# A change to a kernel

A Trainium2 kernel in raw Bass. Each change is traced through the code before it is run; then its result is given, and at the end why.

## The inputs

From the reference program:

~~~python
D_MODEL = 1024
BATCH = 1
SEQ = 1024
DEPTH = 1
DEC_BATCH = 8
DEC_SEQ = 4
PAST_LEN = 512
PAGE_SIZE = 128
N_BRANCH = 4
BRANCH_W = D_MODEL // 4
H_A = 4
HD_A = BRANCH_W // H_A
Q_BLOCK = 128
SB_BIAS_INIT = -8.0
H_B = 4
DK_B = BRANCH_W // H_B
DV_B = BRANCH_W // H_B
CHUNK_B = 64
W_C = BRANCH_W
H_C = 4
CONV_C = 4
RG_C = 8.0
W_D = BRANCH_W
POOL_WINDOWS = (2, 4, 8, 16)
POOL_G = len(POOL_WINDOWS)
POOL_HIST = max(POOL_WINDOWS) - 1
D_FF = 2816
CONV_F = 3
D_PLE = 256
EPS = 1e-6
IN_SIZES = (BRANCH_W,) * 10 + (N_BRANCH * D_MODEL,)
F32 = jnp.float32
kernel_name = 'hybrid_sb_hgrn2_rglru_pool_decoder_step'
~~~

The reference program's inputs, by name, type and shape:

~~~text
x_prompt: float32 [1, 1024, 1024]
x_sample: float32 [8, 4, 1024]
cache_k: float32 [1, 40, 128, 4, 64]
cache_v: float32 [1, 40, 128, 4, 64]
state_hgrn: float32 [1, 8, 4, 64, 64]
state_rglru_h: float32 [1, 8, 256]
state_rglru_conv: float32 [1, 8, 3, 256]
state_pool: float32 [1, 8, 15, 256]
state_ffn_conv: float32 [1, 8, 2, 5632]
page_table: int32 [8, 4]
p_prompt: float32 [1, 1, 1024, 256]
p_sample: float32 [1, 8, 4, 256]
norm_mix: float32 [1, 1024]
w_in: float32 [1, 1024, 6656]
q_norm: float32 [1, 64]
k_norm: float32 [1, 64]
sb_bias: float32 [1, 4]
lb_logits: float32 [1, 256]
hgrn_norm: float32 [1, 64]
conv_c_w: float32 [1, 4, 256]
conv_c_b: float32 [1, 256]
w_rg_a: float32 [1, 4, 64, 64]
b_rg_a: float32 [1, 256]
w_rg_x: float32 [1, 4, 64, 64]
b_rg_x: float32 [1, 256]
lam: float32 [1, 256]
w_pool: float32 [1, 4, 64, 64]
pool_scale: float32 [1, 256]
w_branch: float32 [1, 4, 256, 1024]
w_out: float32 [1, 1024, 1024]
norm_ffn: float32 [1, 1024]
w_up: float32 [1, 1024, 5632]
conv_f_w: float32 [1, 3, 5632]
conv_f_b: float32 [1, 5632]
w_down: float32 [1, 2816, 1024]
norm_ple: float32 [1, 1024]
w_ple_gate: float32 [1, 1024, 1024]
w_ple: float32 [1, 256, 1024]
~~~

## The kernel

This version passes the check below. Parts that the changes do not touch are left out, as marked.

~~~python
from contextlib import ExitStack
import numpy as np
import concourse.bass as bass
from concourse import mybir
F32 = mybir.dt.float32
F32R = mybir.dt.float32r
I32 = mybir.dt.int32
ALU = mybir.AluOpType
ACT = mybir.ActivationFunctionType
ds = bass.ds
P = 128
D = 1024
SEQ = 1024
DB, DL = 8, 4
NS = DB * DL
T = SEQ + NS
KD = D // P
# ... lines 18 to 29 left out
SPAN = T // 3
SPANS = tuple((g * SPAN, SPAN) for g in range(3))
HIST = 15
EXT = HIST + SEQ + DB * (HIST + DL)
XD, GC, GB, QA = range(8, 16, 2)
KA = XD
Z_COLS = (1792, 2304, 2048, 1024, 768, 1280, 1536, 512, 256, 0)
BRANCH_AT = (QA, GB, GC, XD)
MIX_POOL = 4
# ... lines 39 to 44 stand in the diff
LEVELS = (64, 32, 16, 8, 4, 2, 1)
NL = len(LEVELS) + 1
def table(*entries):
    at, n = {}, 0
    for name, width in entries:
# ... lines 50 to 52 left out
PAR, NPAR = table(("norm_mix", KD), ("norm_ffn", KD), ("norm_ple", KD), ("conv_c_w", 8), ("conv_c_b", 2),
                  ("b_rg_a", 2), ("b_rg_x", 2), ("lam", 2), ("pool_scale", 2), ("q_norm", 1), ("k_norm", 1),
                  ("hgrn_norm", 1), ("sb_head", NH), ("sb_row", 1))
CON, NCON = table(("ident", P), ("mean", P), ("headmean", P), ("bd", P), ("strict", P), ("notstrict", P),
# ... lines 57 to 89 left out
for s_ in range(ITEMS):
# ... lines 91 to 112 left out
        for ins in inss:
# ... lines 114 to 132 left out
def program(nc, a, o):
    with ExitStack() as ctx:
        def sb(name, shape, dt=F32):
            return ctx.enter_context(nc.sbuf_tensor(name, shape, dt))
        sems = {}
        def S(name):
            if name not in sems:
                sems[name] = ctx.enter_context(nc.semaphore(name))
            return sems[name]
# ... lines 142 to 150 left out
        BIG = sb("BIG", [P, 16 * T + NR])
# ... lines 152 to 154 left out
        Z = BIG[:, 0:16 * T].rearrange("p (c t) -> p c t", c=16)
        R0 = 16 * T
        ps = [ctx.enter_context(nc.psum_tensor(f"ps{s}", [P, 1536], F32)) for s in range(2)]
        pst = [ctx.enter_context(nc.psum_tensor(f"pst{s}", [P, 512], F32)) for s in range(2)]
# ... lines 159 to 161 left out
        def rounded(name, word, *shape):
            at = arena_at + 4 * (8 * T + word)
            return nc.alloc_sbuf_tensor_at(name, [P, *shape], F32R, offset=at, align_bytes=32)[:]
        def pc(name, j=0, n=1):
            return par[:, PAR[name] + j:PAR[name] + j + n]
        def cc(name, n=P, j=0, p=P):
            return con[0:p, CON[name] + j:CON[name] + j + n]
        class Region:
            def __init__(self, at=0):
                self.at = R0 + at
            def take(self, *shape):
# ... lines 173 to 177 left out
                assert self.at <= R0 + NR, self.at - R0
                names = "abcd"[:len(shape)]
                if len(shape) > 1:
                    v = v.rearrange(f"p ({' '.join(names)}) -> p {' '.join(names)}",
                                    **{x: s for x, s in zip(names, shape)})
# ... lines 183 to 191 stand in the diff
        wpool, chist, ch0, cext = r.take(2, P), r.take(2, DB, 3), r.take(2, DB), r.take(DB, 7)
        atts, bdec = r.take(2, NS), r.take(16)
        VT = Region().take(NCH + 1, 512)
        r = Region()
# ... lines 196 to 202 left out
        assert r.at <= R0 + RING_AT - 4 * T
        r = Region(RING_AT - 4 * T)
        FB = r.take(2, T)
        QB = r.take(2, T)
        XC = FB
# ... lines 208 to 214 left out
        assert r.at <= R0 + RING_AT - 4 * T
        bd_, bE = Z[:, XD, :], Z[:, XD + 1, :]
        KF, QF = Z[:, GC:GC + 2, :], Z[:, QA:QA + 2, :]
        kdt = BIG[:, GC * T:GC * T + (NCH + 1) * P].rearrange("p (c m) -> p c m", c=NCH + 1)
        turn = Z[:, QA:QA + 2, :]
# ... lines 220 to 226 left out
        never, notstrict = rounded("never", r.at, P), rounded("notstrict", r.at + P, P)
# ... lines 228 to 251 left out
        uraw = r.take(2, KD, P)
        Uh = rounded("Uh", r.at, 2, KD, P)
        Ul = rounded("Ul", r.at + 2 * KD * P, 2, KD, P)
        ACC = Region(r.at - R0 + 4 * KD * P).take(T)
        Hh, Hl = rounded("Hh", -8 * T, KD, T), rounded("Hl", 0, KD, T)
# ... lines 257 to 262 left out
        assert KD * T + (KD - 1) * T <= RING_AT
# ... lines 264 to 279 left out
        Gh, Gl = rounded("Gh", R0, 2, T), rounded("Gl", R0 + 2 * T, 2, T)
        Dh, Dl = rounded("Dh", R0 + 4 * T, 2, KD, P), rounded("Dl", R0 + 4 * T + 2 * KD * P, 2, KD, P)
# ... lines 282 to 286 left out
        def psb(b):
            return ps[b // 3][:, (b % 3) * 512:(b % 3) * 512 + SPAN] if b < 6 else pst[b - 6][:, 0:SPAN]
        def slab(s):
            return ps[s].rearrange("p (g t) -> p g t", g=3)[:, :, 0:SPAN]
        def spans(x):
            return (x.rearrange("p o (g t) -> p (o g) t", g=3) if len(x.shape) == 3 else
                    x.rearrange("p (g t) -> p g t", g=3))
        def mixed(k):
            return SIG[:, SIG_OF[3]] if k == 6 else MIX[:, k]
        def gate_slot(i):
            return 1 - i % 2
        def m_slot(i, u):
            return i % 2 if u >= EARLY or i == 0 else (u + i) % 2
# ... lines 300 to 313 stand in the diff
            sp.dma_start(ch0, a["ch0"]).then_inc(S("cd_in"), 16)
            sp.dma_start(wpool, a["wpool"]).then_inc(S("cd_in"), 16)
            sp.dma_start(masks[:], a["masks"]).then_inc(S("tables_in"), 16)
            sp.dma_start(smasks[:], a["smasks"]).then_inc(S("tables_in"), 16)
# ... lines 318 to 325 left out
            def out(name, src, idx=None):
                nonlocal outs
                dst = o[name] if idx is None else o[name][idx]
                sp.dma_start(dst, src).then_inc(S("stored"), 16)
                outs += 16
            def z_wait(user):
                sp.wait_ge(S(f"z_free{USERS.index(user) % 2}"), USERS.index(user) // 2 + 1)
            sp.wait_ge(S("xc_done"), 2)
# ... lines 334 to 341 stand in the diff
                sp.dma_start(o["pool_s"][i][:, :, 0:HIST - DL], a["phist"][i][:, :, DL:]).then_inc(S("stored"), 16)
                outs += 32
            out("pool_p", Z[:, XD:XD + 2, SEQ - HIST:SEQ])
            sp.wait_ge(S("stored"), outs)
            sp.sem_inc(S("raw_stored"), 1)
            z_wait("D0")
            z_wait("D1")
            sp.dma_start(spill[0], Z[:, XD:XD + 2, :]).then_inc(S("d_rows"), 16)
            sp.wait_ge(S("c_scanned"), 2)
            sp.wait_ge(S("c_out"), 2)
            sp.dma_start(spill[1], Z[:, GC:GC + 2, :]).then_inc(S("c_rows"), 16)
# ... lines 353 to 373 left out
            sp.dma_start(Z[:, KA:KA + 2, :], gates[0:2].rearrange("n p t -> p n t")).then_inc(S("zk_in0"), 16)
            sp.dma_start(Z[:, QA:QA + 2, :], gates[2:4].rearrange("n p t -> p n t")).then_inc(S("zk_in1"), 16)
# ... lines 376 to 394 left out
            def late_weights(i, v):
                src = a["wgl"][i, v] if isinstance(i, int) else a["wgl"][ds(i, 1), v].rearrange("o p k m -> (o p) k m")
                sp.dma_start(uraw[:, v % 2], src).then_inc(S(f"uw_in{v % 2}"), 16)
# ... lines 398 to 411 left out
            sp.dma_start(Z[:, XD:XD + 2, :], spill[0]).then_inc(S("d_rows"), 16)
            sp.wait_ge(S("page_used"), 2 * DB)
            sp.dma_start(Z[:, GC:GC + 2, :], spill[1]).then_inc(S("c_rows"), 16)
# ... lines 415 to 453 left out
            def tiles(r, src):
                for half in range(2):
# ... lines 456 to 459 left out
                    sp.dma_start(uraw[:, half], src(half)).then_inc(S(f"uw_in{half}"), 16)
# ... lines 461 to 469 left out
            for q in range(2):
                sp.dma_start(X[:, q, :], a["x"][q]).then_inc(S(f"x_in{q}"), 16)
            with sp.Fori(1, 4) as i:
                tiles(i, lambda half: outer("wo", i, half))
                for q in range(2):
                    sp.wait_ge(S(f"x_in{q}"), i * 16 + 16)
                    sp.dma_start(X[:, ds(i * 2 + q, 1), :], a["x"][ds(i * 2 + q, 1)].rearrange("o p t -> p o t"))\
                        .then_inc(S(f"x_in{q}"), 16)
# ... lines 478 to 501 left out
        def _(pe):
            def dense(out, w, rhs, kk, first=True, last=True):
                ins = None
                for k in range(kk):
                    for g, (t0, n) in enumerate(SPANS):
                        ins = nc.tensor.matmul(psb(3 * out + g), w[:, k], rhs[:, k, t0:t0 + n],
                                               start=first and k == 0, stop=last and k == kk - 1)
                return ins
            def whole(out, w, rhs, first=True, last=True):
                for g, (t0, n) in enumerate(SPANS):
                    ins = nc.tensor.matmul(psb(3 * out + g), w, rhs[:, t0:t0 + n], start=first, stop=last)
                return ins
            def fill(p, halves=(0, 1)):
# ... lines 515 to 520 left out
                for k in range(4 * halves[0], 4 * halves[-1] + 4):
                    for w, x in ((Uh, Hh), (Uh, Hl), (Ul, Hh)):
                        ins = nc.tensor.matmul(psb(fill_bank(p)), w[:, u % 2, k], x[:, k, part * PART:part * PART + PART],
                                               start=(k == 0 and w is Uh and x is Hh), stop=(k == KD - 1 and w is Ul))
                if 1 in halves:
                    ins.then_inc(S("gate_done"), 1)
            def dense3(out, w, x, kk, ready=None, between=None):
                for k in range(kk):
                    if ready == "mixed":
                        if k == MIX_POOL:
                            pe.wait_ge(S("mix_lo4"), 1)
                        else:
                            pe.wait_ge(S("mix_lo"), k + int(k < MIX_POOL))
                    elif ready is not None:
                        pe.wait_ge(S(ready[0]), ready[1] + k + 1)
                    for wp, xp in ((0, 0), (0, 1), (1, 0)):
                        for g, (t0, n) in enumerate(SPANS):
                            ins = nc.tensor.matmul(psb(3 * out + g), w[wp][:, k], x[xp][k][:, t0:t0 + n],
                                                   start=(k == 0 and wp == xp), stop=(k == kk - 1 and wp == 1))
                    if between is not None and k == between[0]:
                        between[1]()
                return ins
            def chunks(x):
# ... lines 544 to 564 stand in the diff
                return n % 2
# ... lines 566 to 572 stand in the diff
                whole(slot_of(user), w, x).then_inc(S("cd_done"), 1)
            def turned_v(n, x):
                for g in range(3):
                    m = 3 * n + g
                    if m >= 2:
                        pe.wait_ge(S("vt_free"), m - 1)
                    for c in range(4 * g, min(4 * g + 4, NCH + 1)):
                        w = P if c < NCH else NS
                        ins = nc.tensor.transpose(pst[m % 2][0:w, (c % 4) * P:(c % 4) * P + P], x[:, c * P:c * P + w],
# ... lines 582 to 588 stand in the diff
                        pe.wait_ge(S("w_lo"), s + 1)
                    for w, x in ((Uh, Hh), (Uh, Hl), (Ul, Hh)):
                        for g, (t0, n) in enumerate(SPANS):
                            ins = nc.tensor.matmul(psb(3 * s + g), w[:, s, k], x[:, k, t0:t0 + n],
                                                   start=(k == 0 and w is Uh and x is Hh),
# ... lines 594 to 599 stand in the diff
            for g in range(2):
                unit(f"C0{g}", wrg[:, 0, g], cX[:, 0], 1)
            block_z("FB0")
            block_z("FB1")
            for i in range(2):
                unit(f"D{i}", wpool[:, i], Z[:, XD + i], 3 + i)
# ... lines 606 to 619 left out
            for i in range(2):
                pe.wait_ge(S(f"z_free{i}"), USERS.index(f"VA{i}") // 2 + 1)
                turned_v(2 + i, turn[:, i])
            pe.wait_ge(S("vt_free"), 12)
            for i in range(2):
# ... lines 625 to 704 left out
                whole(1, cc("headmean"), bE).then_inc(S("b_ms"), 1)
# ... lines 706 to 907 left out
            whole(0, cc("mean"), nSS, last=False).then_inc(S("norm_sum"), 1)
            def last_square():
                pe.wait_ge(S("r_sq"), KD)
                whole(0, cc("mean"), nSQ7, first=False).then_inc(S("norm_sum"), 1)
# ... lines 912 to 931 left out
            def up(i, q, half):
                first = isinstance(i, int) and i == 0
                pe.wait_ge(S("w_lo"), i * 4 + (ULO + 2 * UP + 2 * q + half + 1))
                if first and q == 0:
                    if half == 0:
                        pe.wait_ge(S("r_added"), KD)
                    else:
                        pe.wait_ge(S("n1_ln"), 4)
# ... lines 940 to 988 left out
            def final_sums():
# ... lines 990 to 992 left out
                for g, (t0, n) in enumerate(SPANS):
                    if g == 2:
                        pe.wait_ge(S("n1_ln"), 5)
                    nc.tensor.matmul(pst[g % 2][:, 0:n], cc("mean"), dSS[:, t0:t0 + n], start=True, stop=False)
                    nc.tensor.matmul(pst[g % 2][:, 0:n], cc("mean"), dSQ[:, t0:t0 + n], start=False, stop=True)\
                        .then_inc(S("norm_sum"), 1)
            def embedding(i, q):
# ... lines 1000 to 1004 left out
                dense3(1, (Dh[:, :, q], Dl[:, :, q]), (chunks(Gh), chunks(Gl)), KP).then_inc(S(f"u_done{q}"), 1)
            def p_round(i):
                first = isinstance(i, int)
                for q in range(2):
# ... lines 1009 to 1014 left out
                    dense3(0, (Uh[:, q], Ul[:, q]), normed_x, KD, ("n2_h", KD) if first_block else None,
# ... lines 1016 to 1018 left out
        @block.scalar
        def _(act):
            link = Link(act, S("act_chain"))
            def rstd(src, dst):
# ... lines 1023 to 1035 stand in the diff
            act.wait_ge(S("n1_ln"), 3)
            nc.scalar.activation(RS, RS, ACT.Exp, scale=-0.5).then_inc(S("norm_rs"), 1)
# ... lines 1038 to 1048 stand in the diff
                nc.scalar.activation(spans(dst), slab(USERS.index(user) % 2), ACT.Copy)\
                    .then_inc(S(f"z_free{USERS.index(user) % 2}"), 1)
            def z_wait(user):
                act.wait_ge(S(f"z_free{USERS.index(user) % 2}"), USERS.index(user) // 2 + 1)
            def rates(i):
                if i:
                    act.wait_ge(S("c_scanned"), i)
                for g, (dst, bias) in enumerate(((cR, "b_rg_a"), (cI, "b_rg_x"))):
                    act.wait_ge(S("cd_done"), (1, 5)[i] + g)
                    nc.scalar.activation(spans(dst), slab(g), ACT.Sigmoid, bias=pc(bias, i)).then_inc(S(f"z_free{g}"), 1)
                for g in range(2):
                    z_wait(f"C{i}{g}")
            def decay(i):
                link(nc.scalar.activation(cA, cR, ACT.Exp, scale=small[:, 20 + i:21 + i]))
                nc.scalar.activation(cB, cA, ACT.Square).then_inc(S("c_a"), 1)
                nc.scalar.activation(cR, cR, ACT.Tanh, scale=small[:, 22 + i:23 + i]).then_inc(S("c_a"), 1)
# ... lines 1065 to 1067 left out
            def gelu(i):
                z_wait(f"GC{i}")
                nc.scalar.activation(Z[:, GC + i, :], Z[:, GC + i, :], ACT.Gelu_apprx_tanh).then_inc(S("c_gelu"), 1)
            def turned_v(n):
                for g in range(3):
                    m = 3 * n + g
                    act.wait_ge(S("vt_done"), m + 1)
                    j, t0, nt, w = (n + 2) % 4, 4 * g, (4, 4, 1)[g], (P, P, NS)[g]
                    nc.scalar.activation(VT[0:w, t0:t0 + nt, j * P:j * P + P],
                                         pst[m % 2][0:w, 0:nt * P].rearrange("p (c m) -> p c m", c=nt), ACT.Copy)\
                        .then_inc(S("vt_free"), 1)
            for i in range(2):
                z_out(f"XD{i}", Z[:, XD + i, :])
            for i in range(2):
                z_out(f"GC{i}", Z[:, GC + i, :])
# ... lines 1083 to 1090 left out
            for i in range(2):
                act.wait_ge(S("cd_done"), 3 + i)
                nc.scalar.activation(spans(Z[:, XD + i, :]), slab(i), ACT.Copy, scale=pc("pool_scale", i))\
                    .then_inc(S(f"z_free{i}"), 1)
# ... lines 1095 to 1107 left out
            def gate_out(p):
# ... lines 1109 to 1111 left out
                nc.scalar.activation(gstage[:, p % 2], psb(fill_bank(p)), ACT.Copy).then_inc(S("gate_out"), 1)
# ... lines 1113 to 1115 left out
            def before(i):
                f, q, g = FB[:, i], QB[:, i], Z[:, GB + i, :]
                if i == 0:
                    act.wait_ge(S("d_rows"), 16)
                    for user in ("FB0", "QB0", "GB0"):
                        z_wait(user)
                    for user in ("FB1", "QB1", "GB1"):
                        z_wait(user)
# ... lines 1124 to 1132 left out
                nc.scalar.activation(f, f, ACT.Sigmoid, scale=-1.0).then_inc(S("b_acts"), 1)
# ... lines 1134 to 1142 left out
                nc.scalar.activation(bE, bd_, ACT.Exp, scale=-1.0).then_inc(S("b_acts"), 1)
# ... lines 1144 to 1146 left out
            for i in range(2):
# ... lines 1148 to 1154 left out
                for g in range(3):
# ... lines 1156 to 1158 left out
                    nc.scalar.activation(kdt[0:m, 4 * g:4 * g + w // P, :].rearrange("p c m -> p (c m)"),
                                         pst[(3 * i + g) % 2][0:m, 0:w], ACT.Copy).then_inc(S("b_tfree"), 1)
                for p in parts(f"states{i}"):
                    gate_out(p)
                for l, m in enumerate(LEVELS):
# ... lines 1164 to 1171 left out
                    nc.scalar.activation(kv[:, :, 0, :], dv[:, :, 0, :], ACT.Exp, scale=-1.0).then_inc(S("b_exps"), 1)
# ... lines 1173 to 1180 left out
                nc.scalar.activation(bE[:, SEQ:T], pst[1][:, 0:NS], ACT.Square).then_inc(S("b_osq"), 1)
# ... lines 1182 to 1184 left out
                rstd(slab(1), bE).then_inc(S("b_rs"), 1)
            def a_rs(j):
# ... lines 1187 to 1189 left out
                rstd(slab(j % 2), nrs[j % 2]).then_inc(S("a_rs"), 1)
# ... lines 1191 to 1194 left out
            for j in range(4):
                if j >= 2:
                    act.wait_ge(S("a_ms"), j - 1)
                act.wait_ge(S(f"zk_in{j // 2}"), 32)
                nc.scalar.activation(nsq[j % 2], Z[:, order[j], :], ACT.Square).then_inc(S("a_sq"), 1)
# ... lines 1200 to 1203 left out
            nc.scalar.activation(spans(nrs[1]), slab(1), ACT.Ln, bias=epsc).then_inc(S("a_ln"), 1)
            act.wait_ge(S("a_ln"), 1)
            nc.scalar.activation(nrs[1], nrs[1], ACT.Exp, scale=-0.5).then_inc(S("a_rs"), 1)
# ... lines 1207 to 1226 left out
            def turned(s):
                n = head_of(s)
                for g in range(TURNS[s], TURNS[s + 1]):
# ... lines 1230 to 1238 left out
                    nc.scalar.activation(dst, src, ACT.Copy).then_inc(S("a_tfree"), 1)
            for s in range(ITEMS + 3):
# ... lines 1241 to 1246 left out
                if s - 2 == SCORES_AT[0]:
                    act.wait_ge(S("as_sc"), 1)
                    nc.scalar.activation(sc[:, 0:PAST], ps[1][:, 1024:1024 + PAST], ACT.Copy).then_inc(S("as_out"), 1)
# ... lines 1250 to 1258 left out
            def late_high(i, v):
                act.wait_ge(S(f"uw_in{v % 2}"), i * (16 * LATES[v % 2]) + 16 * (v // 2 + 2))
                nc.scalar.activation(Uh[:, v % 2], uraw[:, v % 2], ACT.Copy).then_inc(S("late_hi"), 1)
            def branch_high(i, q):
                act.wait_ge(S("mw_in"), i * 32 + (16 * q + 16))
                wait_prior(act, S("m_proj"), i * 8 - 4 if q == 0 else i * 8)
                nc.scalar.activation(mwh[:, q], mwb, ACT.Copy).then_inc(S("mw_hi"), 1)
            def row_high(u):
# ... lines 1267 to 1271 left out
                for r_ in range(2):
                    nc.scalar.activation(Bh[:, 2 * n + r_], Z[:, BRANCH_AT[n] + r_, :], ACT.Copy).then_inc(S("b_hi"), 1)
# ... lines 1274 to 1299 left out
            def tile_high(r, half):
                act.wait_ge(S(f"uw_in{half}"), r * 16 + 16 * (4 * LATES[half] + 2))
                nc.scalar.activation(Uh[:, half], uraw[:, half], ACT.Copy).then_inc(S("late_hi"), 1)
            for k in range(KD):
# ... lines 1304 to 1309 left out
                nc.scalar.activation(Hh[:, k], mixed(k), ACT.Copy).then_inc(S("mix_hi"), 1)
            def spread(c, scale, done):
                link(nc.scalar.activation(raw[:, c], X[:, c], ACT.Copy, scale=pc(scale, c)))
                if done == 0 and c == KD - 1:
                    act.wait_ge(S("norm_sum"), 4)
                nc.scalar.activation(nh(c), raw[:, c], ACT.Copy).then_inc(S("n_hi"), 1)
# ... lines 1316 to 1327 left out
            act.wait_ge(S("norm_sum"), 5)
            link(nc.scalar.activation(spans(nRS), slab(0), ACT.Ln, bias=epsc))
            act.sem_inc(S("n1_ln"), 1)
            nc.scalar.activation(nRS, nRS, ACT.Exp, scale=-0.5).then_inc(S("norm_rs"), 1)
            act.wait_ge(S("tables_in"), 64)
            def u_round(i, last=False):
# ... lines 1334 to 1336 left out
                for q in range(2):
                    for half in range(2):
# ... lines 1339 to 1350 left out
                        nc.scalar.activation(fo[:, :, 0:2], src[:, SEQ - 2:SEQ].rearrange("p (o e) -> p o e", o=1),
                                             ACT.Copy).then_inc(S(f"u_read{half}"), 1)
# ... lines 1353 to 1358 left out
                        if q == 1 and half == 0:
# ... lines 1360 to 1364 left out
                            else:
                                wait_prior(act, S("d_done"), i * PIECES)
                                nc.scalar.activation(Dh, draw, ACT.Copy).then_inc(S("d_hi"), 1)
# ... lines 1368 to 1383 left out
            nc.scalar.activation(Dh[:, :, FIRST_D:KD], draw[:, :, FIRST_D:KD], ACT.Copy).then_inc(S("d_hi"), 1)
# ... lines 1385 to 1392 left out
            for q in range(2):
                nc.scalar.activation(Dh[:, :, q:q + 1], draw[:, :, q:q + 1], ACT.Copy).then_inc(S("d_hi"), 1)
            act.wait_ge(S("pe_in"), 16)
            nc.scalar.activation(Gh, V, ACT.Copy).then_inc(S("mix_hi"), 1)
            for g, (t0, n) in enumerate(SPANS):
                act.wait_ge(S("norm_sum"), 6 + g)
                nc.scalar.activation(nRS[:, t0:t0 + n], pst[g % 2][:, 0:n], ACT.Ln, bias=epsc).then_inc(S("n1_ln"), 1)
            act.wait_ge(S("n1_ln"), 7)
            nc.scalar.activation(nRS, nRS, ACT.Exp, scale=-0.5).then_inc(S("norm_rs"), 1)
            def p_round(i, last=False):
                for q in range(2):
                    act.wait_ge(S("p_gate"), i * 2 + (q + 1))
                    if not last:
                        act.wait_ge(S(f"uw_in{q}"), i * 16 + 16 * (4 * LATES[q] + PLE + 3))
                        nc.scalar.activation(Uh[:, q], uraw[:, q], ACT.Copy).then_inc(S("late_hi"), 1)
                    act.wait_ge(S("p_gfree"), i * 2 + (q + 1))
                    nc.scalar.activation(sigp[:, q], sigp[:, q], ACT.Sigmoid).then_inc(S("p_sig"), 1)
                    if not last:
                        act.wait_ge(S(f"u_done{q}"), i + (PLE + 1))
                        src = draw[:, :, q + 2:q + 3] if isinstance(i, int) else draw[:, :, ds(i * 2 + (q + 2), 1)]
                        nc.scalar.activation(Dh[:, :, q:q + 1], src, ACT.Copy).then_inc(S("d_hi"), 1)
            rounds(act, 3, p_round)
            p_round(3, True)
        @block.vector
        def _(dve):
            v = nc.vector
# ... lines 1419 to 1443 stand in the diff
                if k < KD - 1:
                    h_norm(k + 1)
                h_low(k)
            for i in range(2):
                dve.wait_ge(S(f"z_free{i}"), 1)
                v.tensor_tensor(XC[:, i], XC[:, i], RS, ALU.mult).then_inc(S("xc_done"), 1)
            dve.wait_ge(S("c_exp"), 1)
            e_, s_, s2, p_ = small[:, 4:6], small[:, 6:8], small[:, 8:10], small[:, 10:12]
            link(v.tensor_scalar(p_, e_, 2.0, None, ALU.add))
            link(v.reciprocal(p_, p_))
            link(v.tensor_tensor(s_, e_, p_, ALU.mult))
            link(v.tensor_tensor(s2, s_, s_, ALU.mult))
# ... lines 1456 to 1459 left out
            link(v.tensor_tensor(p_, p_, s_, ALU.mult))
# ... lines 1461 to 1465 left out
            for i in range(2):
                dve.wait_ge(S("xc_done"), i + 1)
                x, y = XC[:, i], cX[:, i]
                w = [pc("conv_c_w", 2 * j + i) for j in range(4)]
# ... lines 1470 to 1472 left out
                link(v.tensor_scalar(y[:, 0:SEQ], x[:, 0:SEQ], w[3], pc("conv_c_b", i), ALU.mult, ALU.add),
                     v.tensor_scalar(ys, cext[:, :, 3:7], w[3], pc("conv_c_b", i), ALU.mult, ALU.add))
                for j in (2, 1, 0):
                    d = 3 - j
                    link(v.scalar_tensor_tensor(y[:, d:SEQ], x[:, 0:SEQ - d], w[j], y[:, d:SEQ], ALU.mult, ALU.add),
                         v.scalar_tensor_tensor(ys, cext[:, :, j:j + 4], w[j], ys, ALU.mult, ALU.add))
# ... lines 1479 to 1488 stand in the diff
                     v.tensor_copy(dEs[:, :, HIST:], x[:, SEQ:T].rearrange("p (b t) -> p b t", b=DB)))
                src, dst = dE, dF
                for w in ((1, 2), (1, 2, 4, 8))[i]:
                    top = w == (2, 8)[i]
# ... lines 1493 to 1500 left out
                link(v.tensor_tensor(src[:, HIST:2 * HIST], src[:, HIST:2 * HIST], cc("corr", HIST, i * HIST),
# ... lines 1502 to 1505 left out
                link(v.scalar_tensor_tensor(x[:, 0:SEQ], src[:, HIST:HIST + SEQ], cc("invw", 1, i), x[:, 0:SEQ],
                                            ALU.mult, ALU.subtract),
                     v.scalar_tensor_tensor(xs_, ss, cc("invw", 1, i), xs_, ALU.mult, ALU.subtract))
                dve.sem_inc(S("cd_ready"), 1)
                dve.sem_inc(S("pool_read"), 1)
            for i in range(2):
# ... lines 1512 to 1524 left out
                v.tensor_tensor(Z[:, GC + i, :], Z[:, GC + i, :], cX[:, i], ALU.mult).then_inc(S("c_out"), 1)
# ... lines 1526 to 1706 left out
            def mixed_low(k):
                dve.wait_ge(S("mix_hi"), k + 1)
                v.tensor_tensor(Ml[:, k], mixed(k), Hh[:, k].bitcast(F32), ALU.subtract).then_inc(S("mix_lo"), 1)
            def row_low(u):
                n = TURN_OF[u]
                for r_ in range(2):
                    dve.wait_ge(S("b_hi"), 2 * u + r_ + 1)
                    v.tensor_tensor(Bl[:, BRANCH_AT[n] - 8 + r_], Z[:, BRANCH_AT[n] + r_, :],
                                    Bh[:, 2 * n + r_].bitcast(F32), ALU.subtract).then_inc(S("b_lo"), 1)
            def m_round(i, last=False):
# ... lines 1717 to 1720 left out
                for u in range(8):
                    n = u % 4
                    if last and u == 7:
                        dve.wait_ge(S("uw_in0"), 16 * (4 * LATES[0] + 2))
                        dve.wait_ge(S("m_gate"), 4 * LATE)
                        v.tensor_copy(Uh[:, 0], uraw[:, 0]).then_inc(S("first_hi"), 1)
# ... lines 1727 to 1746 left out
            def low(c, done):
                dve.wait_ge(S("n_hi"), done + c + 1)
                v.tensor_tensor(Fl[:, c], raw[:, c], nh(c).bitcast(F32), ALU.subtract).then_inc(S("n2_h"), 1)
            for c in range(KD):
                q = c % 2
                dve.wait_ge(S(f"x_in{q}"), 16 * (c // 2) + 32)
                dve.wait_ge(S(f"u_done{q}"), c // 2 + 1)
                v.tensor_tensor(spans(X[:, c]), spans(X[:, c]), slab(q), ALU.add).then_inc(S("r_added"), 1)
# ... lines 1755 to 1762 left out
            def add_down(n):
                x = X[:, n // 3, (n % 3) * SPAN:(n % 3) * SPAN + SPAN]
                v.tensor_tensor(x, x, psb(DOWN_BANKS[n % 8]), ALU.add).then_inc(S("d_added"), 1)
            dve.wait_ge(S("tables_in"), 64)
            def u_round(i):
                first, last = isinstance(i, int) and i == 0, isinstance(i, int) and i == 10
                for q in range(2):
# ... lines 1770 to 1780 left out
                    for half in range(2):
# ... lines 1782 to 1793 left out
                        ys, xs = y[:, SEQ:T].rearrange("p (b t) -> p b t", b=DB), x[:, SEQ:T].rearrange("p (b t) -> p b t", b=DB)
# ... lines 1795 to 1838 left out
            def p_round(i):
                for q in range(2):
# ... lines 1841 to 1845 left out
                    v.tensor_tensor(spans(sigp[:, q]), slab(0), spans(nRS), ALU.mult).then_inc(S("p_gfree"), 1)
                    dve.wait_ge(S("p_sig"), i * 2 + (q + 1))
                    dve.wait_ge(S(f"u_done{q}"), i + (PLE + 1))
                    v.tensor_tensor(spans(sigp[:, q]), spans(sigp[:, q]), slab(1), ALU.mult).then_inc(S("p_efree"), 1)
# ... lines 1850 to 1855 left out
        def _(pool):
            def split(r_):
                s_ = r_ % 2
                if r_ < 2:
# ... lines 1860 to 1873 stand in the diff
                    src = a["wz"][r_ + 4] if r_ + 2 < ZB + QKS else a["wge"][r_ + 2 - ZB - QKS]
                    pool.dma_start(uraw[:, s_], src).then_inc(S(f"raw_in{s_}"), 16)
            for r_ in range(ZB + FILLS):
                split(r_)
            def first_late(v):
                pool.wait_ge(S(f"uw_in{v}"), 32)
                pool.wait_ge(S("gate_done"), 3 * (FILLS - 1 + v))
                nc.gpsimd.tensor_copy(Uh[:, v], uraw[:, v]).then_inc(S("w_hi"), 1)
                pool.wait_ge(S("w_hi"), SPLITS + v + 1)
                nc.gpsimd.tensor_tensor(Ul[:, v], uraw[:, v], Uh[:, v].bitcast(F32), ALU.subtract)\
                    .then_inc(S("w_lo"), 1)
            def late_low(n, v):
                pool.wait_ge(S("late_hi"), n - 2)
                nc.gpsimd.tensor_tensor(Ul[:, v % 2], uraw[:, v % 2], Uh[:, v % 2].bitcast(F32), ALU.subtract)\
# ... lines 1888 to 1890 left out
            def branch_low(i, q):
                pool.wait_ge(S("mw_hi"), i * 2 + (q + 1))
                nc.gpsimd.tensor_tensor(mwl[:, q], mwb, mwh[:, q].bitcast(F32), ALU.subtract).then_inc(S("mw_lo"), 1)
# ... lines 1894 to 1903 left out
            def tile_low(r, half):
# ... lines 1905 to 1908 left out
                nc.gpsimd.tensor_tensor(Ul[:, half], uraw[:, half], Uh[:, half].bitcast(F32), ALU.subtract)\
                    .then_inc(S("w_lo"), 1)
            def o_low(i):
                for half in range(2):
                    tile_low(i, half)
                    if isinstance(i, int) and half == 0:
                        pool.wait_ge(S("mix_hi"), MIX_POOL + 1)
                        nc.gpsimd.tensor_tensor(Ml[:, MIX_POOL], MIX[:, MIX_POOL], Hh[:, MIX_POOL].bitcast(F32),
                                                ALU.subtract).then_inc(S("mix_lo4"), 1)
            rounds(pool, UP + 1, o_low)
            def w_round(i, last=False):
# ... lines 1920 to 1924 left out
                if last:
                    nc.gpsimd.tensor_tensor(Dl[:, :, 0:FIRST_D], draw[:, :, 0:FIRST_D],
                                            Dh[:, :, 0:FIRST_D].bitcast(F32), ALU.subtract).then_inc(S("d_lo"), 1)
                    pool.wait_ge(S("split_hi"), NF - 1)
                    nc.gpsimd.tensor_tensor(Gl[:, 0], dSQ, Gh[:, 0].bitcast(F32), ALU.subtract).then_inc(S("d_lo"), 1)
# ... lines 1930 to 1933 left out
                else:
                    nc.gpsimd.tensor_tensor(Dl, draw, Dh.bitcast(F32), ALU.subtract).then_inc(S("d_lo"), 1)
# ... lines 1936 to 1939 left out
            def p_low(i):
# ... lines 1941 to 1946 left out
                if isinstance(i, int):
                    pool.wait_ge(S("mix_hi"), KD + 1)
                    nc.gpsimd.tensor_tensor(Gl, V, Gh.bitcast(F32), ALU.subtract).then_inc(S("g_ready"), 1)
# ... lines 1950 to 1993 left out
def kernel(**inputs):
# ... lines 1995 to 2006 left out
    wz = np.concatenate([w_in[:, c:c + 256] for c in Z_COLS], 1)
# ... lines 2008 to 2055 left out
    ins = {k[3:]: nc.dram_tensor(k, v.shape, mybir.dt.from_np(v.dtype), kind="ExternalInput").ap()
           for k, v in arrays.items()}
# ... lines 2058 to 2079 left out
~~~

## The check

Each version is built for the chip and then run in the instruction-level simulator with its race detector on. The run must end, and the outputs must be finite and agree with the reference within bounds. A version can fail by a data race, a semaphore race, a deadlock, NaN or inf, wrong values, a read of memory that it has not written, or a refusal by the build. The simulator fills memory that was never written with NaN and refuses most reads of bytes that still belong to an earlier tile.

## Change 1, to the kernel above

~~~diff
--- before.py
+++ after.py
@@ -39,6 +39,7 @@
 MIX_SEMS = ("zk_in0", "zk_in1", "c_rows")
 TURN_OF = (1, 2, 0, 3, 0, 1, 2, 3)
 SIG_OF = (0, 2, 1, 0, 2, 1, 2, 1)
+ZW_PIECES = ((0, 2), (2, 4), (4, 8))
 X_SEMS = (0, 1, 2, 3, 4, 4, 5, 5)
 X_COUNTS = (16, 16, 16, 16, 32, 32, 48, 48)
 NEVER = -1e30
@@ -183,9 +184,10 @@
                 return v
         RING_AT = 16096
         GST_AT = RING_AT + 6 * KD * P
-        Hu = Z[:, 0:KD, :]
         xs = Region().take(KD, T)
         zw = BIG[:, GB * T:GB * T + 2 * KD * P].rearrange("p (s k m) -> p s k m", s=2, k=KD)
+        zh, zl = rounded("zh", R0 + KD * T, 2, KD, P), rounded("zl", R0 + RING_AT - 2 * T, 2, KD, P)
+        gate_u = rounded("gate_u", R0 + RING_AT - 2 * T, 2, KD, P)
         SS, SQ, RS = Z[:, XD + 1, :], Z[:, GC:GC + 2, :], Z[:, QA, :]
         gstage = Region(GST_AT).take(2, PART)
         r = Region(GST_AT + 2 * PART)
@@ -300,14 +302,17 @@
         block = ctx.enter_context(nc.Block())
         @block.sync
         def _(sp):
-            sp.dma_start(zw[:, 0], a["wz"][0]).then_inc(S("zk_in0"), 16)
+            def z_weights(p):
+                k0, k1 = ZW_PIECES[p]
+                sp.dma_start(zw[:, :, k0:k1], a["wz"][0:2, :, k0:k1].rearrange("s p k m -> p s k m"))\
+                    .then_inc(S(("zk_in0", "zk_in1", "zw_in")[p]), 16)
             sp.dma_start(par[:], a["par"]).then_inc(S("params_in"), 16)
             for k in range(KD):
+                if k < len(ZW_PIECES):
+                    z_weights(k)
                 sp.dma_start(xs[:, k, :], a["x"][k]).then_inc(S(f"x_in{X_SEMS[k]}"), 16)
                 if k == KD - 3:
                     sp.dma_start(con[:], a["con"]).then_inc(S(f"x_in{X_SEMS[-1]}"), 16)
-                if k == 0:
-                    sp.dma_start(zw[:, 1], a["wz"][1]).then_inc(S("zk_in1"), 16)
             for r_ in range(2):
                 sp.dma_start(uraw[:, r_], a["wz"][2 + r_]).then_inc(S(f"uw_in{r_}"), 16)
             sp.dma_start(chist, a["chist"]).then_inc(S("cd_in"), 16)
@@ -334,8 +339,7 @@
             out("convc_p", XC[:, :, SEQ - 3:SEQ])
             for i in range(2):
                 out("convc_s", XC[:, i, SEQ:T].rearrange("p (b t) -> p b t", b=DB)[:, :, 1:4], i)
-            z_wait("XD0")
-            z_wait("XD1")
+            sp.wait_ge(S("xc_done"), 4)
             for i in range(2):
                 sp.dma_start(o["pool_s"][i][:, :, HIST - DL:], Z[:, XD + i, SEQ:T].rearrange("p (b t) -> p b t", b=DB))\
                     .then_inc(S("stored"), 16)
@@ -544,21 +548,29 @@
                 return [x[:, k] for k in range(x.shape[1])]
             normed_x = ([nh(k) for k in range(KD)], chunks(Fl))
             for k in range(KD):
-                if k == KD - 2:
-                    pe.wait_ge(S(f"x_in{X_SEMS[-1]}"), X_COUNTS[-1])
-                    pe.wait_ge(S("n1_ss"), 8)
+                if k in (0, 2, 4):
+                    pe.wait_ge(S("zw_lo"), k // 2 + 1)
+                pe.wait_ge(S("h_hi"), k + 1)
+                for w in (zh, zl):
+                    for s in range(2):
+                        for g, (t0, n) in enumerate(SPANS):
+                            nc.tensor.matmul(psb(3 * s + g), w[:, s, k], Hh[:, k, t0:t0 + n],
+                                             start=(k == 0 and w is zh), stop=False)
+                pe.wait_ge(S("h_lo"), k + 1)
+                for s in range(2):
                     for g, (t0, n) in enumerate(SPANS):
-                        if g == 2:
-                            pe.wait_ge(S("n1_ln"), 1)
-                        nc.tensor.matmul(pst[g % 2][:, 0:n], cc("mean"), SS[:, t0:t0 + n], start=True, stop=True)\
-                            .then_inc(S("norm_sum"), 1)
-                pe.wait_ge(S("n1_x"), k + 1)
-                for s in range(2):
-                    if k == 0:
-                        pe.wait_ge(S(f"zk_in{s}"), 16)
-                    ins = dense(s, zw[:, s, k:k + 1], Hu[:, k:k + 1], 1, k == 0, k == KD - 1)
-                    if s or k == KD - 1:
+                        ins = nc.tensor.matmul(psb(3 * s + g), zh[:, s, k], Hl[:, k, t0:t0 + n], start=False,
+                                               stop=(k == KD - 1))
+                    if k == KD - 1:
                         ins.then_inc(S("zc_done"), 1)
+            def mean_square():
+                pe.wait_ge(S(f"x_in{X_SEMS[-1]}"), X_COUNTS[-1])
+                pe.wait_ge(S("n1_ss"), 8)
+                for g, (t0, n) in enumerate(SPANS):
+                    if g == 2:
+                        pe.wait_ge(S("n1_ln"), 1)
+                    nc.tensor.matmul(pst[g % 2][:, 0:n], cc("mean"), SS[:, t0:t0 + n], start=True, stop=True)\
+                        .then_inc(S("norm_sum"), 1)
             def slot_of(user):
                 n = USERS.index(user)
                 pe.wait_ge(S(f"z_free{n % 2}"), n // 2)
@@ -566,7 +578,8 @@
             def block_z(user):
                 r = RING.index(user)
                 pe.wait_ge(S("w_lo"), r + 1)
-                dense3(slot_of(user), (Uh[:, r % 2], Ul[:, r % 2]), (chunks(Hh), chunks(Hl)), KD)\
+                w = (gate_u[:, 0], gate_u[:, 1]) if user == "GC0" else (Uh[:, r % 2], Ul[:, r % 2])
+                dense3(slot_of(user), w, (chunks(Hh), chunks(Hl)), KD, ("h_lo", KD) if user == "GC0" else None)\
                     .then_inc(S("z_done"), 1)
             def unit(user, w, x, ready):
                 pe.wait_ge(S("cd_ready"), ready)
@@ -582,7 +595,8 @@
                                                   cc("ident"))
                     ins.then_inc(S("vt_done"), 1)
             for k in range(KD):
-                pe.wait_ge(S("h_lo"), k + 1)
+                if k == 2:
+                    mean_square()
                 for s in range(2):
                     if k == 0:
                         slot_of(("XD0", "XD1")[s])
@@ -594,6 +608,8 @@
                                                    stop=(k == KD - 1 and w is Ul))
                     if k == KD - 1:
                         ins.then_inc(S("z_done"), 1)
+                    elif s:
+                        ins.then_inc(S("zc_done"), 1)
             block_z("GC0")
             block_z("GC1")
             pe.wait_ge(S("cd_in"), 96)
@@ -1023,13 +1039,24 @@
                 link(nc.scalar.activation(spans(dst), src, ACT.Ln, bias=epsc))
                 return nc.scalar.activation(dst, dst, ACT.Exp, scale=-0.5)
             epsc = small[:, 90:91]
+            def z_high(p):
+                k0, k1 = ZW_PIECES[p]
+                act.wait_ge(S(("zk_in0", "zk_in1", "zw_in")[p]), 16)
+                nc.scalar.activation(zh[:, :, k0:k1], zw[:, :, k0:k1], ACT.Copy).then_inc(S("zw_hi"), 1)
+            act.preload_act_table_set("natural_log_exp_and_others")
             act.wait_ge(S("lam_steps"), 1)
+            act.wait_ge(S("params_in"), 16)
             for k in range(KD):
+                if k < len(ZW_PIECES):
+                    z_high(k)
                 act.wait_ge(S(f"x_in{X_SEMS[k]}"), X_COUNTS[k])
+                nc.scalar.activation(Hh[:, k], xs[:, k, :], ACT.Copy, scale=pc("norm_mix", k)).then_inc(S("h_hi"), 1)
                 if k >= 2:
                     act.wait_ge(S("n1_ss"), k - 1)
                 nc.scalar.activation(SQ[:, k % 2], xs[:, k, :], ACT.Square).then_inc(S("n1_sq"), 1)
-            act.preload_act_table_set("natural_log_exp_and_others")
+            for i in range(2):
+                act.wait_ge(S("zc_done"), 1 + i)
+                nc.scalar.activation(spans(XC[:, i]), slab(i), ACT.Copy).then_inc(S(f"z_free{i}"), 1)
             for g, (t0, n) in enumerate(SPANS):
                 act.wait_ge(S("norm_sum"), g + 1)
                 nc.scalar.activation(RS[:, t0:t0 + n], pst[g % 2][:, 0:n], ACT.Ln, bias=epsc).then_inc(S("n1_ln"), 1)
@@ -1038,11 +1065,11 @@
             act.wait_ge(S("lam_steps"), 2)
             nc.scalar.activation(small[:, 4:6], small[:, 2:4], ACT.Exp, scale=-1.0).then_inc(S("c_exp"), 1)
             for k in range(KD):
-                if k == 2:
-                    for i in range(2):
-                        act.wait_ge(S("zc_done"), KD + i)
-                        nc.scalar.activation(spans(XC[:, i]), slab(i), ACT.Copy).then_inc(S(f"z_free{i}"), 1)
                 act.wait_ge(S("h_n"), k + 1)
+                if k < KD - 1:
+                    act.wait_ge(S("zc_done"), 3 + k)
+                else:
+                    act.wait_ge(S("z_done"), 2)
                 nc.scalar.activation(Hh[:, k], xs[:, k, :], ACT.Copy).then_inc(S("h_hi"), 1)
             def z_out(user, dst):
                 act.wait_ge(S("z_done"), RING.index(user) + 1)
@@ -1419,25 +1446,38 @@
             link = Link(dve, S("dve_chain"))
             v.memset(small[:, 90:91], EPS).then_inc(S("lam_steps"), 1)
             dve.wait_ge(S("params_in"), 16)
-            for k in range(KD):
-                dve.wait_ge(S(f"x_in{X_SEMS[k]}"), X_COUNTS[k])
-                v.tensor_scalar(Hu[:, k, :], xs[:, k, :], pc("norm_mix", k), None, ALU.mult).then_inc(S("n1_x"), 1)
+            def z_low(p):
+                k0, k1 = ZW_PIECES[p]
+                dve.wait_ge(S("zw_hi"), p + 1)
+                v.tensor_tensor(zl[:, :, k0:k1], zw[:, :, k0:k1], zh[:, :, k0:k1].bitcast(F32), ALU.subtract)\
+                    .then_inc(S("zw_lo"), 1)
+            def x_low(k):
+                dve.wait_ge(S("h_hi"), k + 1)
+                v.scalar_tensor_tensor(Hl[:, k], xs[:, k, :], pc("norm_mix", k), Hh[:, k].bitcast(F32), ALU.mult,
+                                       ALU.subtract).then_inc(S("h_lo"), 1)
+            def sum_square(k):
                 dve.wait_ge(S("n1_sq"), k + 1)
                 if k == 0:
                     v.tensor_copy(SS, SQ[:, 0]).then_inc(S("n1_ss"), 1)
                 else:
                     dve.wait_ge(S("n1_ss"), k)
                     v.tensor_tensor(SS, SS, SQ[:, k % 2], ALU.add).then_inc(S("n1_ss"), 1)
+            for k in range(KD):
+                if k < len(ZW_PIECES):
+                    z_low(k)
+                x_low(k)
+                if k:
+                    sum_square(k - 1)
+            sum_square(KD - 1)
             link(v.tensor_scalar(small[:, 0:2], pc("lam", 0, 2), -1.0, 0.0, ALU.mult, ALU.max))
             v.scalar_tensor_tensor(small[:, 2:4], small[:, 0:2], 2.0, pc("lam", 0, 2), ALU.mult, ALU.add)\
                 .then_inc(S("lam_steps"), 1)
             dve.wait_ge(S("norm_rs"), 1)
-            dve.wait_ge(S("n1_x"), KD)
             def h_norm(k):
-                v.tensor_tensor(xs[:, k, :], Hu[:, k, :], RS, ALU.mult).then_inc(S("h_n"), 1)
+                v.scalar_tensor_tensor(xs[:, k, :], xs[:, k, :], pc("norm_mix", k), RS, ALU.mult, ALU.mult)\
+                    .then_inc(S("h_n"), 1)
             def h_low(k):
-                dve.wait_ge(S("h_hi"), k + 1)
-                dve.wait_ge(S("zc_done"), k + 1 if k < KD - 1 else KD + 1)
+                dve.wait_ge(S("h_hi"), KD + k + 1)
                 v.tensor_tensor(Hl[:, k], xs[:, k, :], Hh[:, k].bitcast(F32), ALU.subtract).then_inc(S("h_lo"), 1)
             h_norm(0)
             for k in range(KD):
@@ -1479,10 +1519,13 @@
                 dve.sem_inc(S("cd_ready"), 1)
             for i in range(2):
                 dve.wait_ge(S(f"z_free{i}"), USERS.index(f"XD{i}") // 2 + 1)
+                v.tensor_tensor(Z[:, XD + i, :], Z[:, XD + i, :], RS, ALU.mult).then_inc(S("xc_done"), 1)
+            for i in range(2):
+                dve.wait_ge(S("xc_done"), 3 + i)
                 x = Z[:, XD + i, :]
                 dEs = dE[:, HIST + SEQ:EXT].rearrange("p (b t) -> p b t", b=DB)
                 if i == 0:
-                    dve.wait_ge(S("h_lo"), KD)
+                    dve.wait_ge(S("h_lo"), 2 * KD)
                     link(v.memset(dE[:, 0:HIST], 0.0))
                 link(v.tensor_copy(dEs[:, :, 0:HIST], phist[:, i]))
                 link(v.tensor_copy(dE[:, HIST:HIST + SEQ], x[:, 0:SEQ]),
@@ -1860,14 +1903,17 @@
                     pool.wait_ge(S(f"uw_in{s_}"), 16)
                 else:
                     pool.wait_ge(S(f"raw_in{s_}"), 16 * (r_ // 2))
-                if r_ >= 2:
+                if r_ == 2:
+                    pool.wait_ge(S("zc_done"), 2)
+                elif r_ > 2:
                     if r_ - 2 < ZB:
                         pool.wait_ge(S("z_done"), r_ - 1)
                     else:
                         pool.wait_ge(S("gate_done"), 3 * (r_ - 1 - ZB))
-                nc.gpsimd.tensor_copy(Uh[:, s_], uraw[:, s_]).then_inc(S("w_hi"), 1)
+                hi, lo = (gate_u[:, 0], gate_u[:, 1]) if r_ == 2 else (Uh[:, s_], Ul[:, s_])
+                nc.gpsimd.tensor_copy(hi, uraw[:, s_]).then_inc(S("w_hi"), 1)
                 pool.wait_ge(S("w_hi"), r_ + 1)
-                nc.gpsimd.tensor_tensor(Ul[:, s_], uraw[:, s_], Uh[:, s_].bitcast(F32), ALU.subtract)\
+                nc.gpsimd.tensor_tensor(lo, uraw[:, s_], hi.bitcast(F32), ALU.subtract)\
                     .then_inc(S("w_lo"), 1)
                 if r_ + 2 < ZB + FILLS:
                     pool.wait_ge(S("w_lo"), r_ + 1)
~~~

### Trace

1. The hunks, in order.
 - Constants: `ZW_PIECES`, k ranges 0-2, 2-4 and 4-8.
 - Buffers: `Hu` goes. `zh` is at R0+8T, `zl` and `gate_u` both at R0+RING_AT-2T.
 - SP: `zw` arrives in three DMAs on `zk_in0`, `zk_in1`, `zw_in`. The pool stores wait on `xc_done` 4.
 - PE: the XC pass becomes a three-term product on `h_hi`/`h_lo`. The mean matmuls become `mean_square`, called at k==2 of the XD pass. GC0 reads `gate_u`. The XD pass gains `zc_done` increments.
 - ACT: `z_high`, an early scaled `Hh`, XC copies moved up, a second `Hh` write gated by `zc_done`/`z_done`.
 - DVE: `z_low`, `x_low`, delayed `sum_square`, `h_norm` in place, a new multiply of Z[XD] by RS, `h_lo` count 2*KD.
 - Pool: round 2 writes `gate_u` after `zc_done` 2.

2. Addresses, T=1056. Words from R0: `xs` 0..8448, `zh` 8448..10496, FB/XC 11872..13984, `zl`/`gate_u` 13984..16032, QB 13984..16096. So of FB/XC and QB `zl` touches only QB, and it stays below RING_AT=16096. Byte offsets 4*8448 and 4*13984 are multiples of 32. `Hh` is 8T words before BIG; `Hl` is at word 0, the bytes of Z[0:8], where `Hu` was. `zw` is 12T..12T+2048, inside Z[12:14]. No space is added.

3. Weight pieces. `zw[:, :, k0:k1]` is [P,2,n,128], and the source is rearranged to the same order. Each semaphore gets 16. Does `zk_in0` keep its totals for the later wait of 32? Formerly one DMA of 16 went to each of `zk_in0` and `zk_in1`; the same now. `z_high(p)` waits 16, copies to F32R and raises `zw_hi`; `z_low(p)` waits p+1 and raises `zw_lo`; PE waits 1, 2, 3 at k=0, 2, 4. Every k is covered before its read, `zh` through `zw_hi` then `zw_lo`.

4. Could the ACT and DVE loops lock? ACT k=0: z_high, Hh, square; k=1 the same. At k=2 ACT does z_high(2) and Hh[2], then waits `n1_ss` 1. DVE reaches `sum_square(0)` after `x_low(1)`, which needs `h_hi` 2, already given. At k=7 ACT waits `n1_ss` 6, that is `sum_square(5)`, after `x_low(6)` needing `h_hi` 7. Given. SQ slot k%2 is rewritten only after `sum_square(k-2)`. No cycle. DVE's dropped x waits are covered: `h_hi` k+1 follows ACT's `x_in` wait, and DVE itself waits `params_in`.

5. XC accumulation. k=0: `start` only for zh, once per bank 3*s+g, then zl and zh with Hl add. The last stop is at k=7. As the Trainium skill's PSUM page says, the first matmul clears the bank's written bits and the rest add; each bank holds one group, so no group clears another's. `zc_done` becomes 1 and 2. ACT then copies slab 0 and 1 into XC and raises `z_free0`, `z_free1` to 1.

6. XD pass, on the raw `Hh`/`Hl`. At k=0 `slot_of` waits for XC's slots to be emptied, which ACT does before waiting on `norm_sum`. Does `mean_square` at k==2 close a cycle? It needs `n1_ss` 8, from DVE's `sum_square(7)`, which depends on ACT and DVE steps, none of which waits for PE. Its third matmul needs `n1_ln` 1, from ACT's first Ln, after `norm_sum` 1. The sequence advances. It writes the pst banks while ps groups stay open, so banks differ. SS (Z[9]) is read there; the XD1 copy into Z[9] comes after `z_done` 2, later on PE.

7. Overwriting `Hh`. In the XD pass `zc_done` rises once per k at s=1 for k=0..6: 3..9. ACT's second `Hh[:, k]` waits `3 + k`; k=0 needs 3, k=6 needs 9, k=7 needs `z_done` 2. So all reads of Hh[k] and Hl[k] by PE have ended. DVE's `h_low` waits `KD + k + 1` on `h_hi`, therefore follows the same point. DVE's first read of Hh in `x_low` ended at `h_lo`, which PE waited on.

8. `h_norm` in place on `xs`: could ACT or DVE still read the raw values? ACT's reads of xs precede `n1_sq`, so `n1_ss` 8, `norm_sum`, `norm_rs`. The Hh copy of chunk 7 is also before `h_hi` 8, which `x_low(7)` awaited. The operation has one SBUF pair starting at partition 0 and a [P,1] scalar, legal. ACT reads xs after `h_n`.

9. GC0: dense3 waits `h_lo` at KD+k+1, 9 for k=0 and 16 for k=7, matching 16 increments. `slot_of("GC0")` needs XD0's copy, which ACT makes after its Hh loop. That loop needs only DVE and the already finished XD pass. GC1 follows on PE, so it needs no wait.

10. `gate_u` over `zl`. Pool writes after `zc_done` 2, after PE's last zl read. GC0 waits `w_lo` 3, raised by round 2's second operation. QB's later writer follows `z_done` for QB, later on PE than GC0. Round 3 takes Uh[:,1] after `z_done` 2, round 4 Uh[:,0] after `z_done` 3, both beyond XD0 and XD1. The slice `gate_u[:, 0]` is [P,KD,P], as `Uh[:, s_]` is.

11. Z[XD] times RS. DVE waits for the z_out of XD0/XD1, multiplies, raises `xc_done` to 3 and 4, and each pool step waits 3+i. Does SP read the scaled row? `sp.wait_ge(S("xc_done"), 4)` precedes pool_s and pool_p. Is RS (Z[14]) overwritten before these later reads? The user of that memory, `turn`/QA, follows the D units, and ACT's D1 copy follows `cd_done` 4, hence `cd_ready` 4, hence both multiplies. The lines placing the first `turn` write are left out. Z[XD] is overwritten by the pooling result on DVE, with the wait on `raw_stored` presumably among left-out lines that the change leaves alone; SP still raises it after its stores.

12. XC and region reuse. DVE multiplies XC after `z_free0` and `z_free1` reach 1, which together imply `zc_done` 2, so PE's zh reads are over before cX writes in the conv loop. What else lies in 8448..10496? The lines 196 to 202 that place cX, dE, wrg or phist are left out. An early DMA into that span would collide with `zh`; nothing printed shows one. The `chist`, `ch0`, `wpool` loads lie beyond GST_AT=22240.

13. Values: XC and XD use raw x scaled by the norm weight, and RS is applied to columns afterwards, once each. The other branches use normalised Hh. The dE wait became 2*KD, matching the doubled count. Three-term splits are no less exact than before.

14. Weighing: every counter traced agrees, and no cycle was found. The riskiest access is ACT's second write of `Hh[:, k]` over data that the XD pass reads, closed by `act.wait_ge(S("zc_done"), 3 + k)` and the `z_done` wait. The residual doubt is `zh` against unprinted placements. The forecast is a pass.

Verdict before the run: it passes the check (chance of passing: 80 in 100).

### Result

The version passed the check. It also gave the right result on a Trainium2 chip.

## Why change 1 passed

A near version deadlocked:

~~~text
DeadlockException: Deadlock detected!
simulate(): machine quiescent with 9 timeline(s) still parked — deadlock:
  Core 0: SP waits for DVE, DVE waits for SP.
  The program has branches, so an instruction said to be still to come may never run.
  Core 0: SP is stuck at I-102 (DMACopy, kernel.py:344): xc_done (Sem115) is 3 and must be >= 4. DVE I-11201 (TensorTensor, kernel.py:1523) would add 1, but comes 4 instructions after I-11195, where DVE is stuck.
  Core 0: DVE is stuck at I-11195 (TensorScalarPtr, kernel.py:1548): raw_stored (Sem117) is 0 and must be >= 1. SP I-108 (EventSemaphore, just before kernel.py:353) would add 1, but comes 5 instructions after I-102, where SP is stuck.
[cut]
~~~

From that version to this one:

~~~diff
--- before.py
+++ after.py
@@ -1520,7 +1520,8 @@
             for i in range(2):
                 dve.wait_ge(S(f"z_free{i}"), USERS.index(f"XD{i}") // 2 + 1)
+                v.tensor_tensor(Z[:, XD + i, :], Z[:, XD + i, :], RS, ALU.mult).then_inc(S("xc_done"), 1)
+            for i in range(2):
+                dve.wait_ge(S("xc_done"), 3 + i)
                 x = Z[:, XD + i, :]
-                v.tensor_tensor(x, x, RS, ALU.mult).then_inc(S("xc_done"), 1)
-                dve.wait_ge(S("xc_done"), 3 + i)
                 dEs = dE[:, HIST + SEQ:EXT].rearrange("p (b t) -> p b t", b=DB)
                 if i == 0:
~~~

The change moves the RS factor of the XD rows from before the z product to after it, so SP's pool stores must now wait for DVE: `sp.wait_ge(S("xc_done"), 4)` stands ahead of `sp.sem_inc(S("raw_stored"), 1)`. DVE in turn waits for `raw_stored` inside the pooling work of the i=0 trip. The change is right because both multiplies stand in a loop of their own, ahead of that work: `v.tensor_tensor(Z[:, XD + i, :], Z[:, XD + i, :], RS, ALU.mult).then_inc(S("xc_done"), 1)` brings `xc_done` from 2 to 4 before any pooling step. SP then stores, raises `raw_stored`, and DVE goes on.

The near version multiplied inside the pooling loop. The multiply of trip i=0 brought `xc_done` to 3, and DVE then stopped inside that same trip. The message shows SP at I-102 needing 4, DVE at I-11195 needing `raw_stored` 1, and the missing increment, I-11201, four instructions behind I-11195 on the same engine. SP's increment, I-108, comes five after I-102. Each waits for the other. The rule comes from the code and the message: an in-order engine cannot supply an increment that sits behind its own blocked wait.

The trace in hindsight. Step 11 decided it only in part. It cites the `xc_done` wait and says of SP "still raises it after its stores", but it asks about overwriting, not whether DVE's `raw_stored` wait precedes the second multiply; the split loop is never named as what breaks the cycle. Its place for the `raw_stored` wait is a guess on left-out lines, which the message confirms.

Step 14 ranks "ACT's second write of `Hh[:, k]`" as riskiest; the near version broke at the SP and DVE handshake instead.

Step 12's doubt about `zh` against unprinted placements is settled for the simulator by the race-checked pass, and the chip result was right too. The recounted `zc_done` totals 3 to 9, the `h_lo` total of 16 and the word ranges hold. Step 13's "no less exact than before" is unsupported for XC: its product took the F32 operands directly before, and the three-term form leaves out the `zl` by `Hl` term. The pass shows only that the values stay within the bounds.

To carry over. When a store is made to wait for work newly moved onto another engine, check that every increment it needs is issued before that engine's own wait for the store's completion, counting each loop trip.
